# A change to a kernel

A Trainium2 kernel in raw Bass. Each change is traced through the code before it is run; then its result is given, and at the end why.

## The inputs

From the reference program:

~~~python
D_MODEL = 1024
BATCH = 1
SEQ = 1024
DEPTH = 1
N_MIXERS = 2
MLSTM_HEADS = 4
MLSTM_DK = 128
MLSTM_DV = D_MODEL // MLSTM_HEADS
MLSTM_CHUNK = 128
QK_WIDTH = MLSTM_HEADS * MLSTM_DK
V_WIDTH = MLSTM_HEADS * MLSTM_DV
N_GATE_COLS = 4 * MLSTM_HEADS
MLSTM_IN_WIDTH = 2 * QK_WIDTH + 2 * V_WIDTH + N_GATE_COLS
FORGET_BIAS = 3.0
POOL_WINDOWS = (2, 4, 8, 16)
POOL_GROUPS = len(POOL_WINDOWS)
POOL_GROUP_WIDTH = D_MODEL // POOL_GROUPS
D_FF = 4 * D_MODEL
PLE_DIM = 256
N_MLSTM_LAYERS = (DEPTH + N_MIXERS - 1) // N_MIXERS
N_POOL_LAYERS = DEPTH // N_MIXERS
EPS = 1e-6
RWKV_HEADS = 8
RWKV_HEAD_DIM = 64
RWKV_WIDTH = RWKV_HEADS * RWKV_HEAD_DIM
DECAY_LORA = 64
ICLR_LORA = 64
GN_EPS = 64e-5
ATT_HEADS = 8
ATT_HEAD_DIM = 64
ATT_WIDTH = ATT_HEADS * ATT_HEAD_DIM
KV_LATENT = 128
IDX_HEADS = 8
IDX_HEAD_DIM = 64
TOPK_MAX = 256
Q_BLOCK = 128
NUM_BUCKETS = 32
MAX_DISTANCE = 128
NORM_EPS = 1e-6
N_SHIFT = 3 * RWKV_WIDTH + DECAY_LORA + ICLR_LORA
N_IN = sum(COL_SIZES)
def setup_inputs(seed=0):
    out = dict(first_inputs(seed))
    for name, value in second_inputs(seed + 1).items():
        if name != "x":
            out[name + "_2"] = value
    return out
def setup_inputs(seed=0):
    import zlib
    import numpy as np
    out = dict(_drawn_inputs(seed))
    spreads = {}
    factors = {'norm_ple': 8.0,
     'ple_gate_b': 8.0,
     'ada_b_2': 5.023,
     'norm_g_2': 4.541,
     'w2_2': 5.173,
     'a0_2': 2.76,
     'k_k_2': 74.681,
     'k_a_2': 3.061,
     'lnx_g_2': 58.431,
     'lnx_b_2': 200.0,
     'kv_norm_g_2': 8.0,
     'w_uk_2': 4.048,
     'rel_bias_2': 23.42}
    for name, (base, spread) in spreads.items():
        noise = np.random.default_rng([zlib.crc32(name.encode()), seed]).standard_normal(out[name].shape)
        drawn = base * np.exp(spread * noise) if base else spread * noise
        out[name] = __import__('jax').numpy.asarray(drawn.astype(out[name].dtype))
    for name, factor in factors.items():
        out[name] = (out[name] * factor).astype(out[name].dtype)
    return out
~~~

## The kernel

This version passes the check below. Parts that the changes do not touch are left out, as marked.

~~~python
import numpy as np
import concourse.bass as bass
from concourse import mybir
from concourse.alu_op_type import AluOpType as ALU
F32 = mybir.dt.float32
F32R = mybir.dt.float32r
ACT = mybir.ActivationFunctionType
AX = mybir.AxisListType.X
P = 128
T = 1024
D = 1024
HALF = 512
# ... lines 13 to 42 left out
CONSTS = [("ident", 128), ("ones", 128), ("head_ones", 128), ("causal", 128), ("mask_fwd", 128),
# ... lines 44 to 54 left out
RR, RA, RK, RV, RC, RB = 0, 4, 8, 12, 16, 20
def constant_tile():
# ... lines 57 to 61 left out
    put("ident", (i == j).astype(np.float32))
# ... lines 63 to 108 left out
def half(hf):
    return slice(hf * HALF, (hf + 1) * HALF)
class Stream:
    def __init__(self, nc, m, name):
        S = new_semaphore(nc)
# ... lines 114 to 158 left out
    def half_products(self, pe, n, s, hf, tiles):
        m, nc = self.m, self.nc
        for k, (bank, xh, xl, first, final) in enumerate(tiles):
            w = slice(k * P, (k + 1) * P)
            out = m.ps[:, bank, :]
# ... lines 164 to 218 left out
class Units:
    def __init__(self, nc, m, name, halves):
        S = new_semaphore(nc)
# ... lines 222 to 237 left out
    def tile_product(self, n, k, bank, hf, hi, lo):
        m, nc, s = self.m, self.nc, n % SLOTS
        w, out = slice(k * P, (k + 1) * P), m.ps[:, bank, :]
# ... lines 241 to 243 left out
    def half_product_at(self, pe, n, bank, hi_at, lo_at, ready=None):
        m, nc, s = self.m, self.nc, n % SLOTS
        out = m.ps[:, bank, :]
# ... lines 247 to 255 left out
    def half_product(self, pe, n, bank, hf, hi, lo, taken, before, ready=None):
# ... lines 257 to 259 left out
        for k in range(KT):
            if ready is not None:
                ready(k)
            last = self.tile_product(n, k, bank, hf, hi, lo)
# ... lines 264 to 275 left out
def scan_mask(nc, m, u):
    d = SCAN_UNITS[u][0]
    mask = m.const("mask_bwd" if d else "mask_fwd").unsqueeze(1).to_broadcast([P, MH, L])
# ... lines 279 to 281 left out
    d, c, _ = SCAN_UNITS[u]
# ... lines 283 to 288 left out
def mlstm_front(nc, m):
    S = new_semaphore(nc)
    earlier = len(IN_USE)
# ... lines 292 to 329 left out
    def bank(n, hf):
# ... lines 331 to 333 left out
    with nc.Block() as block:
# ... lines 335 to 392 left out
        def _(pe):
            def turn_values(n):
                pe.wait_ge(taken, 2 * n + 2)
                for hf in range(2):
                    if n > V1:
                        pe.wait_ge(v_copied, 2 * (n - V1) + hf - 1)
                    for c in range(4):
                        last = nc.tensor.transpose(m.ps[:, 6 + hf, c * P:(c + 1) * P],
                                                   m.chunk(VSLOT + n % 4, slice(hf * HALF + c * P, hf * HALF + (c + 1) * P)), m.const("ident"))
                    last.then_inc(v_turned, 1)
            def turn_keys(c):
# ... lines 404 to 407 left out
                for h in range(MH):
                    last = nc.tensor.transpose(m.ps[:, 6 + c % 2, h * P:(h + 1) * P],
                                               m.chunk(QK + MH + h, slice(c * L, (c + 1) * L)), m.const("ident"))
                last.then_inc(k_turned, 1)
            def squares_summed(k):
                if k == 3:
                    pe.wait_ge(consts_loaded, 16)
                if 3 <= k < 5:
                    pe.wait_ge(all_added, k - 2)
                    nc.tensor.matmul(m.ps[:, 3 + k, :], m.const("ones"), even[:, half(k - 3)], start=True, stop=True
# ... lines 418 to 421 left out
            def gate_product(k, hf):
                w, out = gate_hi[:, k * GATE_COLS:(k + 1) * GATE_COLS], m.ps[0:GATE_COLS, bank(0, hf), :]
                nc.tensor.matmul(out, w, m.rounded(XF + k, half(hf)), start=(k == 0), stop=False)
                return nc.tensor.matmul(out, w, m.rounded(XR + k, half(hf)), start=False, stop=(k == KT - 1))
            for k in range(KT):
# ... lines 427 to 429 left out
                for n in range(2):
                    if n and k == 0:
                        pe.wait_ge(st.lo_ready, 2)
                    for hf in range(2):
                        last = st.tile_product(n, k, bank(n, hf), hf, XF, XR) if n else gate_product(k, hf)
                        if k == KT - 1:
                            last.then_inc(st.products, 1)
            for n in range(2, FRONT):
                for hf in range(2):
                    j = 2 * n + hf
                    st.half_product(pe, n, bank(n, hf), hf, XF, XR, taken, j - BANKS + 1, squares_summed if j == 4 else None)
# ... lines 441 to 448 left out
                if n == 11:
                    pe.wait_ge(v_copied, 16)
                    pe.wait_ge(exp_ready, 4)
                    for q, r in enumerate((g, w, em)):
                        nc.tensor.transpose(m.ps[:, 6, 64 * q:64 * q + 64], r, m.const("ident")[0:64, 0:64]
# ... lines 454 to 529 left out
        def _(dve):
# ... lines 531 to 568 left out
            for hf in range(2):
# ... lines 570 to 573 left out
                nc.vector.tensor_tensor(gates[:, hf, :], m.ps[0:GATE_COLS, bank(0, hf), :], m.rmix[0:GATE_COLS, half(hf)], ALU.mult
# ... lines 575 to 579 left out
            for n in range(1, FRONT):
# ... lines 581 to 584 left out
                for hf in range(2):
# ... lines 586 to 588 left out
                    nc.vector.tensor_tensor(m.chunk(to, half(hf)), m.ps[:, bank(n, hf), :], m.rmix[:, half(hf)], ALU.mult
# ... lines 590 to 644 left out
    S = new_semaphore(nc)
    earlier = len(IN_USE)
# ... lines 647 to 853 left out
        S = new_semaphore(nc)
# ... lines 855 to 889 left out
        _, i, o = where(s)
# ... lines 891 to 951 left out
def block_one_tail(nc, m):
    S = new_semaphore(nc)
# ... lines 954 to 1018 left out
    with nc.Block() as block:
# ... lines 1020 to 1134 left out
        def _(pe):
# ... lines 1136 to 1139 left out
            def token_sums(bank, tile):
                return nc.tensor.matmul(m.ps[:, bank, :], m.const("ones"), tile, start=True, stop=True)
            def turn_heads(f):
                for hf in range(2):
# ... lines 1144 to 1147 left out
                    for c in range(4):
                        last = nc.tensor.transpose(m.ps[:, 4 + q % 4, c * P:(c + 1) * P],
                                                   m.chunk(HS + 4 * hf + c, slice(f * P, (f + 1) * P)), m.const("ident"))
# ... lines 1151 to 1158 left out
            def ada_columns(f):
                pe.wait_ge(ada_added, 8 * f)
                pe.wait_ge(mlp.taken, taken_before(f) + 2 * PAIRS + 1)
                for c in range(2):
                    for t in range(4):
                        ins = nc.tensor.matmul(m.ps[:, PAIRS, 4 * c + t:4 * c + t + 1], acc[c][:, t * P:(t + 1) * P],
                                               m.const("ones")[:, 0:1], start=True, stop=True)
                ins.then_inc(ada_turned, 1)
            def block_sum(tile, t, col):
                return nc.tensor.matmul(m.ps[:, 6, col:col + 1], tile[:, t * P:(t + 1) * P], m.const("ones")[:, 0:1],
                                        start=True, stop=True)
            def block_spread(bank, stat, t, col):
                return nc.tensor.matmul(m.ps[:, bank, t * P:(t + 1) * P], stat[:, col:col + 1].to_broadcast([P, P]),
                                        m.const("ident"), start=True, stop=True)
# ... lines 1173 to 1322 left out
            def turn(bank, chunk, hf, done):
                for t in range(4):
                    last = nc.tensor.transpose(m.ps[:, bank, t * P:(t + 1) * P],
                                               m.chunk(chunk, slice(hf * HALF + t * P, hf * HALF + (t + 1) * P)), m.const("ident"))
# ... lines 1327 to 1338 left out
            def after_unit(i):
                hf, u = divmod(i, NA)
                if u == 2:
                    pe.wait_ge(ckv_squared, hf + 1)
                    nc.tensor.matmul(m.ps[:, 4, :], m.const("ones"), ckv_r[hf], start=True, stop=True).then_inc(ckv_summed, 1)
# ... lines 1344 to 1365 left out
        def _(act):
# ... lines 1367 to 1420 left out
            def keep_bank(f, i, o):
                act.wait_ge(mlp.products, PER_PHASE * f + PAIRS * (i + 1) if i == P1 else PER_PHASE * f + PAIRS * i + o + 1)
                if i == P1:
                    if f == 0 and o == 0:
                        act.wait_ge(mlp.stored[P1], 32)
                    to, bank = mlp.raw(1, P1, o), mlp.bank1(o)
                elif i == P5:
                    to, bank = mlp.c22(o), mlp.bank2(o)
                else:
# ... lines 1430 to 1433 left out
                    to, bank = mlp.c12(o), mlp.bank1(o)
                nc.scalar.copy(to, bank).then_inc(mlp.copied, 1)
# ... lines 1436 to 2085 left out
def select_and_project(nc, m):
    S = new_semaphore(nc)
# ... lines 2088 to 2125 left out
    with nc.Block() as block:
# ... lines 2127 to 2216 left out
        def _(pe):
# ... lines 2218 to 2226 left out
            def head_sums(done):
                for hf in range(2):
                    nc.tensor.matmul(m.ps[:, 4 + hf, :], m.const("head_ones"), X[:, half(hf)], start=True, stop=True
# ... lines 2230 to 2361 left out
        def _(dve):
# ... lines 2363 to 2379 left out
            for i, (b, h) in enumerate(index_units):
# ... lines 2381 to 2389 left out
                if h == AH - 1:
                    dve.wait_ge(relu_used, i + 1)
                    nc.vector.tensor_tensor(acc[:, n - P:n], acc[:, n - P:n], m.const("causal"), ALU.add).then_inc(masked, 1)
# ... lines 2393 to 2422 left out
def sparse_attention(nc, m):
    S = new_semaphore(nc)
# ... lines 2425 to 2451 left out
    with nc.Block() as block:
        @block.sync
        def _(sp):
# ... lines 2455 to 2467 left out
            for b in range(NB):
                sp.wait_ge(scores_ready, AH * (b + 1))
                cols = slice(b * P, (b + 1) * P)
                sp.dma_start(m.chunk(RR, cols, n=8), m.d["scan_in"][0:8, :, cols].rearrange("a p t -> p a t")
# ... lines 2472 to 2474 left out
        def _(pe):
# ... lines 2476 to 2488 left out
            def turn(u):
# ... lines 2490 to 2493 left out
                for kb in range(b + 1):
                    last = nc.tensor.transpose(m.ps[:, 4 + kb // 4, (kb % 4) * P:(kb % 4 + 1) * P],
                                               s[u % 4][:, kb * P:(kb + 1) * P], m.const("ident"))
                last.then_inc(turned, 1)
            def outputs(k):
# ... lines 2499 to 2518 left out
                for q in range(2):
                    last = nc.tensor.matmul(m.ps[64 * q:64 * q + 64, pair_bank(k), P:2 * P],
                                            recip[k % 2][:, q:q + 1].to_broadcast([P, 64]), m.const("ident"), start=True, stop=True)
# ... lines 2522 to 2577 left out
        def _(dve):
            nc.vector.memset(sel0[:, 0:P], 0.0)
            nc.vector.tensor_scalar(sel0[:, P:2 * P], m.const("causal"), -1.0, DROP, ALU.is_lt, ALU.mult).then_inc(sel_ready, 1)
            def logits(u):
                b, h = units[u]
                n, w = P * (b + 1), min(256, P * (b + 1))
                if h == 0:
                    dve.wait_ge(biased, b + 1)
                dve.wait_ge(scores_ready, u + 1)
                if u >= 4:
                    dve.wait_ge(turned, u - 3)
                x, sc = s[u % 4], bank_set[u % 2]
                if n > w:
                    nc.vector.scalar_tensor_tensor(x[:, 0:n - w], sc[:, 0:n - w], m.relfar[:, h:h + 1],
                                                   score_rows(m, b)[:, 0:n - w], ALU.add, ALU.add).then_inc(acc_step, 1)
                nc.vector.tensor_tensor(x[:, n - w:n], sc[:, n - w:n], bsel[b % 2][:, h, 256 - w:], ALU.add
                                        ).then_inc(logits_done, 1)
                if n > w:
                    dve.wait_ge(acc_step, AH * (b - 2) + h + 1)
                dve.wait_ge(logits_done, u + 1)
                nc.vector.tensor_reduce(nmax[b % 2][:, h:h + 1], x[:, 0:n], AX, ALU.max, negate=True).then_inc(max_ready, 1)
            def invert_sums(k):
                b, h = units[2 * k]
                dve.wait_ge(exp_ready, 2 * k + 2)
                if k >= 2:
                    dve.wait_ge(o_ready, k - 1)
                nc.vector.reciprocal(recip[k % 2], sums[b % 2][:, h:h + 2]).then_inc(inverse, 1)
            def scale(k):
                b, h = units[2 * k]
                dve.wait_ge(o_ready, k + 1)
                dve.wait_ge(spread_copied, k + 1)
                nc.vector.tensor_tensor(m.chunk(YB + h // 2, slice(b * P, (b + 1) * P)), m.ps[:, pair_bank(k), 0:P], spread[k % 2],
                                        ALU.mult).then_inc(y_done, 1)
            logits(0)
            logits(1)
            dve.wait_ge(v_made, 2)
            nc.vector.tensor_copy(value_tile(1), m.ps[:, 7, :]).then_inc(v_taken[1], 1)
            for u in range(N):
                if u + AHEAD < N:
                    logits(u + AHEAD)
                if u % 2:
                    invert_sums(u // 2)
                    if u >= 3:
                        scale(u // 2 - 1)
            scale(PAIRS - 1)
    for sem in m.retired:
        nc.release_semaphore(sem)
def make_finish_stream(nc, m):
    m.finish = Units(nc, m, "finish", FINISH_HALVES)
def rwkv_scan(nc, m):
    S = new_semaphore(nc)
    mats, mats_masked = S("chunk_products"), S("chunk_products_masked")
    turned, tok_copied = S("tok_turned"), S("tok_copied")
    first_rows, first_cols, invt_ready, zero_state = S("inverse_rows0"), S("inverse_cols0"), S("inverse_turned0"), S("zero_state")
    y1, y1_masked, y1_cleared = S("inverse_y1"), S("inverse_y1_masked"), S("inverse_y1_cleared")
    q0, q1, rows_grown, cols_grown = S("inverse_q0"), S("inverse_q1"), S("inverse_rows_grown"), S("inverse_cols_grown")
    g_ready, z_ready, z_copied = S("g_ready"), S("z_ready"), S("z_copied")
    u_ready, u_copied, s_ready, s_added, s_scaled = S("u_ready"), S("u_copied"), S("s_ready"), S("s_added"), S("s_scaled")
    rs_ready, y_ready, y_copied = S("rs_ready"), S("y_ready"), S("y_copied")
    w, t = m.wflat, m.tflat
    mats_s = [w[:, 2048 * b + 2048:2048 * b + 4096].rearrange("p (d h a x) -> p d h a x", d=2, h=2, a=RP) for b in range(3)]
    inv, invt = [t[:, 0:512], t[:, 1536:2048]], [t[:, 512:1024], t[:, 2048:2560]]
    z_s = t[:, 3840:4096]
    x0 = t[:, 2816:3328]
    y1s = [None, m.xtra[:, 0:512], m.xtra[:, 512:1024], m.xtra[:, 1024:1536], t[:, 1024:1536], t[:, 3328:3840]]
    st = t[:, 2560:2816].rearrange("p (a v) -> p a v", a=RP)
    NPAIR = NC
    LAST = LEVELS - 1
    COLS_BANK, U_BANK = 7, 4
    eye = m.const("eye2")
    def tile64(q):
        return slice(64 * q, 64 * q + 64)
    def heads(ap):
        return ap.rearrange("p (b a c) -> p b a c", a=RP, b=2)
    def hx(ap, p, hh):
        return heads(ap)[:, hh, p, :]
    def cell(p):
        return slice(p * RL, p * RL + RL)
    def second_cell(p):
        return slice(256 + p * RL, 256 + p * RL + RL)
    def both_keys(c, p, rows=slice(None)):
        return m.chunk((RK, RB)[c // 8] + p, slice(c % 8 * P, c % 8 * P + P), rows=rows)
    def all_keys(c):
        return m.chunk((RK, RB)[c // 8], slice(c % 8 * P, c % 8 * P + P), n=RP)
    def keys(c, p, hh):
        return both_keys(c, p)[:, 64 * hh:64 * hh + 64]
    def values_home(c):
        i = c // 2
        chunk, at = (RV, i) if c % 2 == 0 else (RC, NPAIR - 3 + i) if i < 3 else (RV, i - 3)
        return chunk, slice(at * P, at * P + P)
    def values(c, p, hh, rows=slice(None)):
        chunk, cols = values_home(c)
        return m.chunk(chunk + p, slice(cols.start + 64 * hh, cols.start + 64 * hh + 64), rows=rows)
    def all_values(c, rows):
        chunk, cols = values_home(c)
        return m.chunk(chunk, cols, rows=rows, n=RP).rearrange("r a (b x) -> r b a x", b=2)
    def products_bank(n, par):
        return 2 * (n % 2) if n else 2 + 2 * par
    def keys_bank(n):
        return 2 * (n % 2) if n else 6
    def blocks(ap, l, q):
        return ap.rearrange("r (n two s) -> r n two s", two=2, s=1 << l)[:, :, q, :]
    def compact(ap, l):
        return ap.rearrange("r (n s) -> r n s", s=1 << l)
    def half_cell(p, at=0):
        return slice(at + 32 * p, at + 32 * p + 32)
    def rows_bank(i, hh):
        return 2 * (i % 2) + hh
    def q1_place(i, l, hh):
        return (COLS_BANK, 128 * hh) if l < LAST else (rows_bank(i, hh), 128)
    def rows_count(i, l, hh):
        return 2 * ((LAST - 1) * i + l - 1) + hh + 1
    def cols_count(i, l, hh):
        return 2 * (LAST * i + l - 1) + hh + 1
    def chunk_cols(c):
        return slice(RL * c, RL * c + RL)
    groups = [(p, par) for p in range(RP) for par in range(2)]
    z_loaded = [S(f"attn_z_loaded{k}") for k in range(4)]
    gb_loaded, attn_gated, attn_hi, attn_lo = S("gb_loaded"), S("attn_gated"), S("attn_hi"), S("attn_lo")
    with nc.Block() as block:
        @block.sync
        def _(sp):
            for k in range(4):
                sp.wait_ge(mats_masked, 2 * k + 1)
                load_projected(sp, m, 13 + 4 + k, Z_AT + k, z_loaded[k])
            for k in range(4):
                sp.wait_ge(mats_masked, 4 * k + 2)
                load_projected(sp, m, 21 + KT + k, GB_AT[k], gb_loaded)
            sp.wait_ge(attn_gated, 4)
            for k in range(4, KT):
                sp.wait_ge(mats_masked, 4 * k + 2)
                load_projected(sp, m, 21 + KT + k, GB_AT[k], gb_loaded)
                if k > 5:
                    m.finish.load(sp, k - 6, finish_weights(m, k - 6))
            sp.wait_ge(gb_loaded, 16 * KT)
        @block.tensor
        def _(pe):
# ... lines 2715 to 2728 left out
            def turn_values(n):
                pe.wait_ge(mats_masked, 4 * n + 4)
                for p in range(RP):
                    last = nc.tensor.transpose(m.ps[:, rows_bank(n, 0), p * P:(p + 1) * P], m.chunk(RV + p, slice(n * P, (n + 1) * P)), m.const("ident"))
                last.then_inc(turned, 1)
            def turn_keys(n):
                if n:
                    pe.wait_ge(tok_copied, 4 * n + 2)
                for par in range(2):
                    for p in range(RP):
                        last = nc.tensor.transpose(m.ps[:, keys_bank(n) + par, p * P:(p + 1) * P], both_keys(2 * n + par, p),
                                                   m.const("ident"))
# ... lines 2741 to 2759 left out
            def q1_product(i, l, hh, p, par):
                o = tile64(par ^ hh)
                bank, at = q1_place(i, l, hh)
                return nc.tensor.matmul(m.ps[o, bank, half_cell(p, at)], hx(y1s[l], p, hh)[o],
# ... lines 2764 to 2784 left out
            def growth_of_level(i, l):
                n = 2 * (LAST * i + l - 1)
                pe.wait_ge(y1_masked, n + 1)
                if l == 1:
                    pe.wait_ge(invt_ready, i + 1)
                if l == LAST:
                    for hh in range(2):
                        if hh:
                            pe.wait_ge(y1_masked, n + 2)
                        pe.wait_ge(cols_grown, cols_count(i, l - 1, hh))
                        for p, par in groups:
                            last = q1_product(i, l, hh, p, par)
                        last.then_inc(q1, 1)
                    return
                for p, par in groups:
                    last = q0_product(i, l, 0, p, par)
                last.then_inc(q0, 1)
                pe.wait_ge(y1_masked, n + 2)
                if l > 1:
                    pe.wait_ge(cols_grown, cols_count(i, l - 1, 1))
                for p, par in groups:
                    last = q0_product(i, l, 1, p, par)
                    other = q1_product(i, l, 0, p, par)
                last.then_inc(q0, 1)
                other.then_inc(q1, 1)
            def values_through(c):
                par, k = c % 2, tile64(1 - c % 2)
                if c:
                    pe.wait_ge(s_added, c)
                for p in range(RP):
                    for hh in range(2):
                        last = nc.tensor.matmul(m.ps[tile64(par ^ hh), U_BANK + 1, second_cell(p)],
                                                mats_s[c // 2 % 3][k, par, hh, p, 64:128], values(c, p, hh, k),
                                                start=(p == 0), stop=False, skip_group_check=True)
                last.then_inc(g_ready, 1)
            def read_state(c):
                if c:
                    pe.wait_ge(s_scaled, c)
                else:
                    pe.wait_ge(zero_state, 1)
                pe.wait_ge(g_ready, c + 1)
                for p in range(RP):
                    for hh in range(2):
                        last = nc.tensor.matmul(m.ps[tile64(c % 2 ^ hh), U_BANK + 1, second_cell(p)],
                                                m.chunk(RA + p, chunk_cols(c), rows=tile64(hh)), st[tile64(hh), p, :],
                                                start=False, stop=True, skip_group_check=True)
                last.then_inc(z_ready, 1)
            def apply_inverse(c):
                par = c % 2
                if par == 0:
                    pe.wait_ge(cols_grown, cols_count(c // 2, LAST, 1))
                pe.wait_ge(z_copied, c + 1)
                if c:
                    pe.wait_ge(y_copied, c)
                for p in range(RP):
                    for hh in range(2):
                        o = tile64(par ^ hh)
                        last = nc.tensor.matmul(m.ps[tile64(par), U_BANK + hh, cell(p)],
                                                hx(invt[c // 2 % 2], p, hh)[o], z_s[o, cell(p)], start=True, stop=True)
                last.then_inc(u_ready, 1)
            def use_u(c):
                pe.wait_ge(u_copied, c + 1)
                for p in range(RP):
                    for hh in range(2):
                        last = nc.tensor.matmul(m.ps[tile64(hh), U_BANK, second_cell(p)], st[tile64(hh), p, :],
                                                m.chunk(RR + p, chunk_cols(c), rows=tile64(hh)), start=(p == 0), stop=False,
                                                skip_group_check=True)
                last.then_inc(rs_ready, 1)
                for p in range(RP):
                    for hh in range(2):
                        last = nc.tensor.matmul(m.ps[tile64(hh), U_BANK + 1, second_cell(p)], keys(c, p, hh), values(c, p, hh),
                                                start=True, stop=True)
                last.then_inc(s_ready, 1)
                pe.wait_ge(rs_ready, c + 1)
                for p in range(RP):
                    for hh in range(2):
                        last = nc.tensor.matmul(m.ps[tile64(hh), U_BANK, second_cell(p)], values(c, p, hh),
# ... lines 2862 to 2871 stand in the diff
                rows_of_level(i, 1)
                if n < NPAIR:
# ... lines 2874 to 2914 stand in the diff
            nc.gpsimd.memset(m.xtra[:], 0.0).then_inc(y1_cleared, 1)
            for l in (4, 5):
                nc.gpsimd.memset(y1s[l], 0.0).then_inc(y1_cleared, 1)
            lv = m.const("level0t").unsqueeze(1).to_broadcast([P, RP, RL])
            def gate_attention(k):
                pool.wait_ge(z_loaded[k], 16)
                nc.gpsimd.tensor_tensor(m.chunk(YB + k), m.chunk(YB + k), m.chunk(Z_AT + k), ALU.mult).then_inc(attn_gated, 1)
            def rest_of_attention(k):
                pool.wait_ge(attn_hi, k + 1)
                nc.gpsimd.tensor_tensor(m.rounded(YB + k), m.chunk(YB + k), m.rounded(YB_HI + k).bitcast(F32), ALU.subtract
                                        ).then_inc(attn_lo, 1)
            def attention_work(i):
                if i < 4:
                    gate_attention(i)
                else:
                    rest_of_attention(i - 4)
            for i in range(NPAIR):
                if i:
                    pool.wait_ge(invt_ready, i)
                    pool.wait_ge(mats_masked, 4 * i + 1)
                    attention_work(i - 1)
                    pool.wait_ge(attn_gated, min(i, 4))
                    pool.wait_ge(attn_lo, max(i - 4, 0))
                for n, (par, hh) in enumerate(((0, 0), (0, 1), (1, 0), (1, 1))):
                    r = tile64(par)
                    if n:
                        pool.wait_ge(first_cols, 4 * i + n)
                    pool.wait_ge(mats_masked, 4 * i + n + 1)
                    nc.gpsimd.tensor_tensor(heads(x0)[tile64(par ^ hh), hh], mats_s[i % 3][r, par, hh, :, 64:128], lv[r],
                                            ALU.mult).then_inc(first_cols, 1)
                pool.wait_ge(first_cols, 4 * i + 4)
                if i > 1:
                    pool.wait_ge(u_ready, 2 * i - 2)
                nc.gpsimd.tensor_tensor(invt[i % 2].rearrange("p (a b) -> p a b", b=RL), x0.rearrange("p (a b) -> p a b", b=RL),
                                        eye.unsqueeze(1).to_broadcast([P, 2 * RP, RL]), ALU.add).then_inc(invt_ready, 1)
            attention_work(NPAIR - 1)
        @block.scalar
        def _(act):
            def by_pair(ap):
                return ap.rearrange("p (a x) -> p a x", a=RP)
            def keep_values(n):
                act.wait_ge(turned, 2 * n + 1)
                for par in range(2):
                    k = tile64(1 - par)
                    chunk, cols = values_home(2 * n + par)
                    nc.scalar.copy(m.chunk(chunk, cols, rows=k, n=RP),
                                   by_pair(m.ps[k, rows_bank(n, 0), :])).then_inc(tok_copied, 1)
            def keep_keys(n):
                act.wait_ge(turned, 2 * n + 2)
                for par in range(2):
                    nc.scalar.copy(all_keys(2 * n + par), by_pair(m.ps[:, keys_bank(n) + par, :])).then_inc(tok_copied, 1)
            def keep_z(c):
                act.wait_ge(z_ready, c + 1)
                nc.scalar.copy(z_s, m.ps[:, U_BANK + 1, 256:512]).then_inc(z_copied, 1)
            def keep_u(c):
                r = tile64(c % 2)
                act.wait_ge(u_ready, c + 1)
                nc.scalar.copy(all_values(c, r), m.ps[r, U_BANK:U_BANK + 2, 0:256].rearrange("r b (a x) -> r b a x", a=RP)
                               ).then_inc(u_copied, 1)
            def keep_output(c):
                act.wait_ge(y_ready, c + 1)
                nc.scalar.copy(m.chunk(RC, chunk_cols(c), n=RP), by_pair(m.ps[:, U_BANK, 256:512])).then_inc(y_copied, 1)
            def round_attention(k):
                act.wait_ge(attn_gated, k + 1)
                nc.scalar.copy(m.rounded(YB_HI + k), m.chunk(YB + k)).then_inc(attn_hi, 1)
            keep_values(0)
            keep_keys(0)
# ... lines 2982 to 3005 stand in the diff
                return ap.rearrange("p (a x) -> p a x", a=RP)
            def by_head(ap):
                return ap.rearrange("p (a b) -> p a b", b=RL)
            ra = m.const("mask_ra").unsqueeze(1).to_broadcast([P, RP, P])
            def mask_products(n, par):
                for hh in range(2):
                    dve.wait_ge(mats, 4 * n + 2 * par + 2)
                    nc.vector.tensor_tensor(mats_s[n % 3][:, par, hh], by_pair(m.ps[:, products_bank(n, par) + hh, :]), ra, ALU.mult
                                            ).then_inc(mats_masked, 1)
            def first_inverse(n):
                for h in range(2):
                    dve.wait_ge(y1, 2 * LEVELS * n + 2)
                    nc.vector.tensor_tensor(by_head(inv[n % 2][:, 256 * h:256 * h + 256]), by_head(m.ps[:, rows_bank(n, h), 0:256]),
                                            eye.unsqueeze(1).to_broadcast([P, RP, RL]), ALU.add).then_inc(first_rows, 1)
            def mask_level(i, l, h):
                lv = blocks(m.const("levels")[:, l * RL:(l + 1) * RL], l, 0).unsqueeze(1).to_broadcast([P, RP, RL >> (l + 1), 1 << l])
                dve.wait_ge(y1, 2 * (LEVELS * i + l) + h + 1)
                nc.vector.tensor_tensor(blocks(y1s[l][:, 256 * h:256 * h + 256], l, 0).rearrange("r (a n) s -> r a n s", a=RP),
                                        compact(m.ps[:, rows_bank(i, h), 0:128], l).rearrange("r (a n) s -> r a n s", a=RP),
                                        lv, ALU.mult).then_inc(y1_masked, 1)
            def grow_rows(i, l, h):
                x = blocks(inv[i % 2][:, 256 * h:256 * h + 256], l, 0)
                dve.wait_ge(q0, rows_count(i, l, h))
                nc.vector.tensor_tensor(x, x, compact(m.ps[:, rows_bank(i, h), 0:128], l), ALU.add).then_inc(rows_grown, 1)
            def grow_cols(i, l, h):
                x = blocks(invt[i % 2][:, 256 * h:256 * h + 256], l, 1)
                bank, at = q1_place(i, l, h)
                dve.wait_ge(q1, cols_count(i, l, h))
                nc.vector.tensor_tensor(x, x, compact(m.ps[:, bank, at:at + 128], l), ALU.add).then_inc(cols_grown, 1)
            def masks(i, l):
                mask_level(i, l, 0)
                mask_level(i, l, 1)
                if l > 1:
                    grow_cols(i, l - 1, 1)
            def growth(i, l):
                if l < LAST:
                    for h in range(2):
                        grow_rows(i, l, h)
                    grow_cols(i, l, 0)
                else:
                    for h in range(2):
                        grow_cols(i, l, h)
            def add_state(c):
                dve.wait_ge(s_ready, c + 1)
                nc.vector.tensor_tensor(st, st, by_pair(m.ps[:, U_BANK + 1, 256:512]), ALU.add).then_inc(s_added, 1)
                dve.wait_ge(s_added, c + 1)
                nc.vector.tensor_tensor(st, st, m.pl[:, :, c:c + 1].to_broadcast([P, RP, RL]), ALU.mult
                                        ).then_inc(s_scaled, 1)
            dve.wait_ge(zero_state, 1)
            mask_products(0, 0)
            mask_products(0, 1)
            first_inverse(0)
            dve.wait_ge(y1_cleared, 3)
            for i in range(NPAIR):
                a, n = 2 * i - 2, i + 1
                masks(i, 1)
                if n < NPAIR:
                    mask_products(n, 0)
                growth(i, 1)
                masks(i, 2)
                if n < NPAIR:
# ... lines 3067 to 3083 stand in the diff
GB_AT = [24, 25, 26, 27, 32, 33, 34, 35]
MERGED_HI = [28, 29, 30, 31, 36, 37, 38, 39]
YB_LO, YB_HI = 28, 36
Z_AT = 32
PASS = KT // 2
FINISH_HALVES = [4] * (2 * PASS) + [1] * (2 * KT)
def load_projected(sp, m, n, chunk, loaded):
    sp.dma_start(m.chunk(chunk).rearrange("p (h t) -> p h t", h=2), m.d["hn_out"][n].rearrange("h p t -> p h t")
                 ).then_inc(loaded, 16)
def finish_weights(m, n):
    if n < 2 * PASS:
        return m.d["w_pab"][1 - n // PASS][n % PASS]
    return m.d["w_o"][(n - 2 * PASS) % KT]
def finish_outputs(nc, m, out):
    S = new_semaphore(nc)
    st = m.finish
    JA, JO = 4 * PASS, 8 * PASS
    N = 2 * RP
    unit = [divmod(n, 2) for n in range(N)]
    bonus_loaded, z_loaded, ga_loaded = [S(f"bonus_loaded{p}") for p in range(RP)], S("z_loaded"), [S(f"ga_loaded{k}") for k in range(KT)]
    x_loaded = [S(f"residual_loaded{k}") for k in range(KT)]
    meaned, centred, squared, summed, var, rooted = [S("gn_" + x) for x in ("mean", "centred", "squared", "summed", "var", "rooted")]
    inverse, normed, bonus_ready, gn_sum, gn_gated = S("gn_inverse"), S("gn_normed"), S("bonus_biased"), S("gn_bonus_added"), S("gn_gated")
    y_hi, y_lo = S("rwkv_hi"), S("rwkv_lo")
    taken, merged, m_hi, m_lo = S("finish_bank_taken"), S("merged"), S("merged_hi"), S("merged_lo")
    o_squared, o_added, o_summed, o_var, o_rooted = S("out_squared"), S("out_square_added"), S("out_summed"), S("out_variance"), S("out_rooted")
    o_inverse, o_scaled, o_stored = S("out_inverse"), S("out_scaled"), S("out_stored")
    gsq = [m.chunk(F_GA + n // 2, half(n % 2)) for n in range(N)]
    rt = [m.tmp[:, n, :] for n in range(N)]
    osq = [m.tmp[:, q, :] for q in range(2)]
    S1 = [m.tmp[:, 2 + hf, :] for hf in range(2)]
    o_spread, o_spread_copied, o_gained, o_scaled_too = S("out_spread"), S("out_spread_copied"), S("out_gained"), S("out_scaled_by_pool")
    factors, POOL_TILES = m.tmp[:, 4, :], (0, 1)
    stat = [m.gcols[:, 2, 4 * hf:4 * hf + 4] for hf in range(2)]
    def rwkv(p, hf):
        return m.chunk(RC + p, half(hf))
    def pair_product(pe, j, n, out_chunk, hf, hi, lo, ready=None, tiles=range(4)):
        s, nn = n % SLOTS, out_chunk % 2
        if 0 in tiles:
            pe.wait_ge(st.lo_ready, n + 1)
            if j >= 8:
                pe.wait_ge(taken, j - 7)
            else:
                pe.wait_ge(var, N)
        for k in tiles:
            if ready is not None:
                ready(k)
            w = slice((nn * 4 + k) * P, (nn * 4 + k + 1) * P)
            o = m.ps[:, j % 8, :]
            nc.tensor.matmul(o, m.hi4[:, s, w], m.rounded(hi + k, half(hf)), start=(k == 0), stop=False)
            nc.tensor.matmul(o, m.hi4[:, s, w], m.rounded(lo + k, half(hf)), start=False, stop=False)
            last = nc.tensor.matmul(o, m.lo4[:, s, w], m.rounded(hi + k, half(hf)), start=False, stop=(k == 3))
        if 3 in tiles:
            last.then_inc(st.products, 1)
    with nc.Block() as block:
        @block.sync
        def _(sp):
            for p in range(RP):
                for hf in range(2):
                    sp.dma_start(m.chunk(F_BONUS + p, half(hf)), m.d["bonus"][2 * p + hf]).then_inc(bonus_loaded[p], 16)
            st.load(sp, 2, finish_weights(m, 2))
            st.load(sp, 3, finish_weights(m, 3))
            for k in range(4):
                load_projected(sp, m, 13 + k, F_Z + k, z_loaded)
            sp.wait_ge(summed, N)
            for k in range(KT):
# ... lines 3150 to 3168 left out
        def _(pe):
            for n, (p, hf) in enumerate(unit):
                nc.tensor.matmul(m.ps[:, n, :], m.const("head_ones"), rwkv(p, hf), start=True, stop=True).then_inc(meaned, 1)
            for n in range(N):
                pe.wait_ge(squared, n + 1)
                nc.tensor.matmul(m.ps[:, n, :], m.const("head_ones"), gsq[n], start=True, stop=True).then_inc(summed, 1)
# ... lines 3175 to 3186 left out
            def last_sums(hf):
# ... lines 3188 to 3190 left out
                for t in range(4):
                    w = slice(t * P, (t + 1) * P)
                    last = nc.tensor.matmul(m.ps[:, 4 + hf, t:t + 1], S1[hf][:, w], m.const("ones")[:, 0:1],
                                            start=True, stop=(hf == 0))
                    if hf:
                        last = nc.tensor.matmul(m.ps[:, 4 + hf, t:t + 1], osq[1][:, w], m.const("ones")[:, 0:1],
                                                start=False, stop=True)
                last.then_inc(o_summed, 1)
            def spread_to(bank, hf):
                for t in range(4):
                    last = nc.tensor.matmul(m.ps[:, bank, t * P:(t + 1) * P], stat[hf][:, t:t + 1].to_broadcast([P, P]),
                                            m.const("ident"), start=True, stop=True)
# ... lines 3203 to 3206 left out
            def keep_warm(n):
                for _ in range(n):
                    nc.tensor.matmul(m.ps[:, 0, :], m.hi4[:, 3, 0:P], m.rounded(MERGED_HI[0], half(1)), start=True, stop=True)
# ... lines 3210 to 3229 left out
            keep_warm(7)
            last_sums(1)
            keep_warm(4)
# ... lines 3233 to 3442 left out
def build(nc, stop=None):
# ... lines 3444 to 3464 left out
        def chunk(c, cols=slice(None), rows=slice(None), n=None, plus=None):
            store, k = stores[c // 8], c % 8
            if n is not None:
                return store[rows, k:k + n, cols]
            return store[rows, k if plus is None else plus + k, cols]
        return chunk
    m.chunk, m.rounded = view(regions), view(regions_r)
# ... lines 3472 to 3481 left out
    m.ps = nc.alloc_psum_tensor("ps", [P, 8, HALF], F32)
# ... lines 3483 to 3487 left out
    m.ra = m.chunk(RR, n=8).rearrange("p (g a) t -> p g a t", a=4)
# ... lines 3489 to 3492 left out
    m.const = lambda name: m.consts[:, CCOL[name]:CCOL[name] + dict(CONSTS)[name]]
# ... lines 3494 to 3573 left out
~~~

## The check

Each version is built for the chip and then run in the instruction-level simulator with its race detector on. The run must end, and the outputs must be finite and agree with the reference within bounds. A version can fail by a data race, a semaphore race, a deadlock, NaN or inf, wrong values, a read of memory that it has not written, or a refusal by the build. The simulator fills memory that was never written with NaN and refuses most reads of bytes that still belong to an earlier tile.

## Change 1, to the kernel above

~~~diff
--- before.py
+++ after.py
@@ -2862,10 +2862,15 @@
                                                 mats_s[c // 2 % 3][:, c % 2, hh, p, 0:64], start=False, stop=True,
                                                 skip_group_check=True)
                 last.then_inc(y_ready, 1)
+            def keep_warm(n, bank):
+                for _ in range(n):
+                    nc.tensor.matmul(m.ps[:, bank, :], m.const("ident"), m.chunk(RR, half(0)), start=True, stop=True)
             chunk_products(0, 0)
             chunk_products(0, 1)
+            keep_warm(2, 6)
             turn_values(0)
             turn_keys(0)
+            keep_warm(2, 2)
             first_level(0)
             for i in range(NPAIR):
                 a, n = 2 * i - 2, i + 1
@@ -2874,41 +2879,40 @@
                     chunk_products(n, 0)
                 growth_of_level(i, 1)
                 if i:
-                    values_through(a)
-                    read_state(a)
+                    apply_inverse(a)
                 rows_of_level(i, 2)
                 if n < NPAIR:
                     chunk_products(n, 1)
                 growth_of_level(i, 2)
                 if i:
-                    apply_inverse(a)
+                    use_u(a)
                 rows_of_level(i, 3)
                 if n < NPAIR:
                     turn_values(n)
+                growth_of_level(i, 3)
                 if i:
-                    use_u(a)
-                growth_of_level(i, 3)
+                    values_through(a + 1)
+                    read_state(a + 1)
                 rows_of_level(i, 4)
                 if n < NPAIR:
                     turn_keys(n)
-                if i:
-                    values_through(a + 1)
                 growth_of_level(i, 4)
                 if i:
-                    read_state(a + 1)
+                    apply_inverse(a + 1)
                 rows_of_level(i, 5)
-                if i:
-                    apply_inverse(a + 1)
                 if n < NPAIR:
                     first_level(n)
-                growth_of_level(i, 5)
                 if i:
                     use_u(a + 1)
-            for c in (2 * NPAIR - 2, 2 * NPAIR - 1):
-                values_through(c)
-                read_state(c)
-                apply_inverse(c)
-                use_u(c)
+                growth_of_level(i, 5)
+                values_through(a + 2)
+                read_state(a + 2)
+            apply_inverse(2 * NPAIR - 2)
+            use_u(2 * NPAIR - 2)
+            values_through(2 * NPAIR - 1)
+            read_state(2 * NPAIR - 1)
+            apply_inverse(2 * NPAIR - 1)
+            use_u(2 * NPAIR - 1)
         @block.gpsimd
         def _(pool):
             nc.gpsimd.memset(st, 0.0).then_inc(zero_state, 1)
@@ -2982,24 +2986,25 @@
             for i in range(NPAIR):
                 a, n = 2 * i - 2, i + 1
                 if i:
-                    keep_z(a)
                     keep_u(a)
-                if n < NPAIR:
-                    keep_values(n)
-                if i:
                     keep_output(a)
                 if i < 4:
                     round_attention(i)
                 if n < NPAIR:
+                    keep_values(n)
+                if i:
+                    keep_z(a + 1)
+                if n < NPAIR:
                     keep_keys(n)
                 if i:
-                    keep_z(a + 1)
                     keep_u(a + 1)
                     keep_output(a + 1)
-            for c in (2 * NPAIR - 2, 2 * NPAIR - 1):
-                keep_z(c)
-                keep_u(c)
-                keep_output(c)
+                keep_z(a + 2)
+            keep_u(2 * NPAIR - 2)
+            keep_output(2 * NPAIR - 2)
+            keep_z(2 * NPAIR - 1)
+            keep_u(2 * NPAIR - 1)
+            keep_output(2 * NPAIR - 1)
         @block.vector
         def _(dve):
             def by_pair(ap):
@@ -3067,17 +3072,17 @@
                     mask_products(n, 1)
                 growth(i, 2)
                 masks(i, 3)
-                growth(i, 3)
                 if i:
                     add_state(a)
+                growth(i, 3)
                 masks(i, 4)
                 growth(i, 4)
                 masks(i, 5)
                 if n < NPAIR:
                     first_inverse(n)
-                growth(i, 5)
                 if i:
                     add_state(a + 1)
+                growth(i, 5)
             for c in (2 * NPAIR - 2, 2 * NPAIR - 1):
                 add_state(c)
 F_GA, F_X, F_Z, F_BONUS, F_HI = 0, 8, 12, 8, 20
~~~

### Trace

1. The hunks, in the diff's order.
 - PE, prologue: new `keep_warm(n, bank)`, matmuls of `ident` with `m.chunk(RR, half(0))`. `keep_warm(2, 6)` runs after `chunk_products(0, 1)`, and `keep_warm(2, 2)` after `turn_keys(0)`.
 - PE, pair loop: `values_through` and `read_state` of an even chunk move to the end of the previous pair's iteration. `apply_inverse`, `use_u` and the odd chunk's steps move earlier or past a level. Banks 4 and 5, `z_s`, `st`, `invt`, and z/u/s/y semaphores.
 - PE, tail: chunk 14 starts at `apply_inverse`; chunk 15 is whole.
 - ACT: `keep_z(a + 2)` closes each iteration; `keep_values(n)` moves after `round_attention(i)`; the tail matches.
 - DVE: `add_state(a)` goes before `growth(i, 3)`, `add_state(a + 1)` before `growth(i, 5)`.

2. Does `keep_warm(2, 6)` hit a bank in use? `products_bank(0, par)` gives 2 and 4, so DVE masks out of banks 2 to 5. `keys_bank(0)` is 6, read by ACT only after `turned` 2, which PE raises later. PE matmuls complete in program order (the Trainium skill, TensorE page), so the transpose lands last in bank 6. Closed.

3. Does `keep_warm(2, 2)` overwrite products that DVE has yet to read? Bank 2 holds `chunk_products(0, 0)`. Before it on PE stands `turn_values(0)` with `pe.wait_ge(mats_masked, 4 * n + 4)`, so 4. DVE raises `mats_masked` twice in `mask_products(0, 0)` and twice in `(0, 1)`, so 4 means all reads are finished. ACT reads bank 0, then 6 and 7. The next writer of bank 2 is `chunk_products(1, 0)`, on PE. No collision.

4. Are the operands of `keep_warm` written and legal? `ident` is `[128,128]`, the chunk slice `[128,512]`, both fp32 views; the output is one whole bank. RR is filled in `sparse_attention` by `m.chunk(RR, cols, n=8)`; the wait that ends those loads lies in left-out lines. The semaphores made in `rwkv_scan` include none for that load, and no printed line of this block writes chunk 0. This rests on the unseen wait.

5. Pair 0: `a = -2`, so the iteration ends with `values_through(0)` and `read_state(0)`.
 - Who has written `values(0, ...)` rows 64:128? `keep_values(0)`, raising `tok_copied` to 2. `turn_keys(0)` does not wait, but `turn_keys(1)`, earlier in this iteration, waits for `4 * 1 + 2 = 6`.
 - `mats_s[0]` is complete by `mats_masked` 4. Bank 5 was released by the same wait.
 - `st` needs `zero_state` 1, waited in `read_state`.
 - `keep_z(0)` now writes `z_s` = `t[:, 3840:4096]` during pair 0. The neighbour is `y1s[5]` at 3328:3840; no overlap. Closed.

6. Accumulation bits. `values_through(c)` opens bank 5 with `start=(p == 0)` and `read_state(c)` adds. A first matmul clears bits over the whole bank and its written quadrants (the Trainium skill, PSUM page), so an `apply_inverse` between them would spoil the sum, as it writes bank 5 with `start=True`. In the new order the two calls are always adjacent. In `use_u` the bank 4 group opens and closes inside one call, and only bank 5 gets other starts in between. Growth products go to bank 7 or `rows_bank`. Sums are kept.

7. Banks 4 and 5 between engines, chunk c.
 - `values_through(c)` waits `s_added` c, so DVE has read bank 5 of chunk c-1.
 - `apply_inverse(c)` waits `z_copied` c+1 and `y_copied` c, so ACT has read banks 5 and 4.
 - `use_u(c)` waits `u_copied` c+1. `add_state(c)` waits `s_ready` c+1, and nothing rewrites bank 5 before `s_added` c+1.
 - `keep_output(c)` reads bank 4 while `values_through(c+1)` writes only bank 5. All close on waits inside the functions, which moved with them.

8. `st` on DVE: a same-engine read after write needs a wait. `add_state(c)` reads what scaling c-1 wrote; its `s_ready` c+1 comes from `use_u(c)`, after `read_state(c)` waited `s_scaled` c. The order is transitive, and the second operation waits `s_added`. `use_u` reads `st` before raising `s_ready`.

9. `invt`. With LAST = 5 (levels 1 to 5 in `y1s`), `apply_inverse(2)` in pair 2 waits `cols_count(1, 5, 1)` = 2·(5+4)+2 = 20. DVE gives that in `growth(1, 5)`, served by `growth_of_level(1, 5)`, already issued. Pool's rewrite for pair 2 waits `u_ready` 2, the end of `apply_inverse(1)` in pair 1. Later, pair 7 waits 12, which is `apply_inverse(11)` in pair 6. Safe.

10. `mats_s` and RV reuse. In pair i, `mask_products(i+1)` rewrites the slot of pair i-2, whose last reader `use_u(2i-3)` ran in pair i-1; `mats` comes from later PE work. `keep_values(n)` rewrites rows 0:64 of slot n-3, for n = 4 slot 1: chunk 2, last used in pair 2. `turned` 9 is raised in pair 3, after it. Closed.

11. Deadlock, middle trip i = 3 (a = 4, n = 4).
 - PE `apply_inverse(4)` waits `z_copied` 5: ACT's `keep_z(4)` ended iteration 2. `y_copied` 4: `keep_output(3)` in iteration 2.
 - `use_u(4)` needs ACT's first call, `keep_u(4)`. Then `keep_output(4)`.
 - ACT `round_attention(3)` now stands before `keep_values(4)`. It needs `attn_gated` 4, from Pool's iteration 4: `invt_ready` 4 (Pool's own, with `u_ready` 4 met) and `mats_masked` 17, from DVE after `masks(3, 1)`, with products issued early by PE. The z load needs only `mats_masked` 7. No dependence on `tok_copied` 18.
 - `growth_of_level(3, 3)` needs `masks(3, 3)`, placed before `add_state(4)`. Then `values_through(5)` waits `s_added` 5, from `add_state(4)`, fed by `use_u(4)`. `growth(3, 3)` follows, its products already issued.
 - `turn_keys(4)` waits 18 from `keep_values(4)`. `keep_z(5)` follows on ACT, and `read_state(5)` precedes on PE. Next pair up `turn_keys(4)` with `keep_keys(4)`, then `apply_inverse(5)` with `keep_u(5)`.
 - `first_inverse(4)` is served by `first_level(4)`. `use_u(5)` feeds `add_state(5)` before `growth(3, 5)`; PE then issues `growth_of_level(3, 5)` and waits `s_added` 6, already on the way.
 No cycle. The body of `first_level` is left out; its likely Pool inputs have no dependence on later PE work.

12. Pair 0 and the end. At i = 0 ACT runs `round_attention(0)`, `keep_values(1)`, `keep_keys(1)`, `keep_z(0)`; PE produces in that order. At i = 7 PE does `read_state(14)` and ACT `keep_z(14)`. The tails run u, y of 14, then z, u, y of 15; DVE adds 14 and 15. Chunks 0 to 15 each occur once on every engine. The semaphores retain their single incrementing engines.

13. Level work: `rows_of_level`, `growth_of_level`, `chunk_products`, the turns and `first_level` retain their relative order, so unseen waits among them see the same counts.

14. Weighing. No fault was found. The riskiest new access is the dummy write of bank 2, closed by `pe.wait_ge(mats_masked, 4 * n + 4)`; next is the early `values_through(0)`, closed by `turn_keys(1)`. The residual doubt is the unseen end of the RR load and the left-out PE functions. The forecast is a pass.

Verdict before the run: it passes the check (chance of passing: 88 in 100).

### Result

The version passed the check. It also gave the right result on a Trainium2 chip.

## Why change 1 passed

A near version failed with a data race:

~~~text
PsumBankConflict: PSUM bank conflict (core 0): Activation READ(ps) and the earlier PE WRITE(ps) both use PSUM bank 6, partitions 0-31, and nothing orders them: the earlier instruction is PE instruction #8412 and engine Activation is only synchronized with PE instructions through #8410.
Prior Instruction I-20427 :  PE Matmult out=[dt.float32@ps_set+3072:[[4096, 128], [1, 512]]] in=[dt.float32@region0_set:[[8192, 128], [1, 512]], dt.float32@con_set:[[1408, 128], [1, 128]]] start_tensor_calc=True stop_tensor_calc=True tile_size=(128, 128) tile_position=(0, 0) 
[cut]
~~~

From that version to this one:

~~~diff
--- before.py
+++ after.py
@@ -2644,5 +2644,5 @@
     NPAIR = NC
     LAST = LEVELS - 1
-    COLS_BANK, U_BANK, SPARE_BANK = 7, 4, 6
+    COLS_BANK, U_BANK = 7, 4
     eye = m.const("eye2")
     def tile64(q):
@@ -2863,13 +2863,13 @@
                                                 skip_group_check=True)
                 last.then_inc(y_ready, 1)
-            def keep_warm(n):
+            def keep_warm(n, bank):
                 for _ in range(n):
-                    nc.tensor.matmul(m.ps[:, SPARE_BANK, :], m.const("ident"), m.chunk(RR, half(0)), start=True, stop=True)
+                    nc.tensor.matmul(m.ps[:, bank, :], m.const("ident"), m.chunk(RR, half(0)), start=True, stop=True)
             chunk_products(0, 0)
             chunk_products(0, 1)
-            keep_warm(2)
+            keep_warm(2, 6)
             turn_values(0)
             turn_keys(0)
-            keep_warm(2)
+            keep_warm(2, 2)
             first_level(0)
             for i in range(NPAIR):
~~~

The easiest place to break is the dummy write after `turn_keys(0)`. A PE write is safe only in a bank and quadrant whose earlier readers PE has already waited for.

In the near version both calls wrote `SPARE_BANK`, which was 6, and `keys_bank(0)` is also 6. `turn_keys(0)` raises `turned` to 2. `keep_keys(0)` on ACT then reads banks 6 and 7, and with `n` = 0 `turn_keys` takes no wait on `tok_copied`. The message fits: output offset 3072 is 6·512, the operands have the shapes of RR and `ident`, and Activation is synchronized with PE only through #8410, while the write is #8412. Likely #8410 is the last transpose, #8412 the second dummy of the second call, and the reader `keep_keys(0)`. The message names no source line.

Now the second call uses bank 2. `products_bank(0, 0)` put products there, and their reader is DVE in `mask_products(0, 0)`. `turn_values(0)` has already run `pe.wait_ge(mats_masked, 4 * n + 4)`, so all four masks are done. The next printed writer of bank 2 is `chunk_products(1, 0)`, on PE too.

The first call keeps bank 6 safely, since it precedes the transposes that `turned` 2 covers. That collisions count by bank and quadrant is stated by the Trainium skill's PSUM page; the missing order comes from the message.

The trace in hindsight. The forecast was right. Step 3 decided it: bank 2, its DVE readers and the wait for `mats_masked` 4. Step 2 closed the first call on bank 6.



Recounted: `turn_keys(1)` waits for 6, `cols_count(1, 5, 1)` is 20, pair 7 waits `u_ready` 12, and `turn_keys(4)` waits for 18.

Step 4 rested on the unseen wait for the RR load, and step 11 on a guess at the body of `first_level`. The result settles both for the check: no race, unwritten read or deadlock was found. The chip run gave the right result.

To carry over. When filler matmuls are added between transposes and their copy, check for each call which engine last reads the chosen PSUM bank and whether PE has already waited for that read. The same bank can be safe before the signalling transpose and racy after it.
